# A change to a kernel

A Trainium2 kernel in Tile. Each change is traced through the code before it is run; then its result is given, and at the end why.

## The inputs

From the reference program:

~~~python
D_MODEL = 1024
BATCH = 1
SEQ = 256
DEPTH = 2
N_MEM = 256
D_FF = 2816
EPS = 1e-6
GLA_HEADS = 4
GLA_DK = D_MODEL // 2 // GLA_HEADS
GLA_DV = D_MODEL // GLA_HEADS
GLA_GATE_RANK = 16
GLA_GATE_TAU = 16.0
GLA_CHUNK = 64
MLA_HEADS = 8
MLA_Q_RANK = 384
MLA_KV_RANK = 256
MLA_NOPE = 128
MLA_ROPE = 64
MLA_DV = 128
ROPE_BASE = 10000.0
Q_BLOCK = 128
MEM_HEADS = 4
MEM_DH = 128
MEM_Q_WIDTH = MEM_HEADS * MEM_DH
MIX_WIDTH = D_MODEL + MEM_Q_WIDTH
GLA_WIDTHS = (GLA_HEADS * GLA_DK, GLA_HEADS * GLA_DK, GLA_HEADS * GLA_DV,
              GLA_GATE_RANK, GLA_HEADS * GLA_DV, MEM_Q_WIDTH)
GLA_IN = sum(GLA_WIDTHS)
GLA_SPLITS = tuple(int(c) for c in np.cumsum(GLA_WIDTHS)[:-1])
MLA_WIDTHS = (MLA_Q_RANK, MLA_KV_RANK, MLA_ROPE, MEM_Q_WIDTH)
MLA_IN = sum(MLA_WIDTHS)
MLA_SPLITS = tuple(int(c) for c in np.cumsum(MLA_WIDTHS)[:-1])
N_GLA = (DEPTH + 1) // 2
N_MLA = DEPTH // 2
RET_HEADS = 4
RET_QK_DIM = 128
RET_V_DIM = 256
MLSTM_HEADS = 4
MLSTM_QK_DIM = 128
def setup_inputs(seed=0):
    out = dict(first_inputs(seed))
    for name, value in second_inputs(seed + 1).items():
        if name != "x":
            out[name + "_2"] = value
    return out
def setup_inputs(seed=0):
    import zlib
    import numpy as np
    out = dict(_drawn_inputs(seed))
    spreads = {}
    factors = {'ffn1_norm': 3.849,
     'ffn2_norm': 5.106,
     'mix_norm': 2.693,
     'mem_norm': 8.0,
     'memq_norm': 8.0,
     'memk_norm': 8.0,
     'gla_b_alpha': 2.801,
     'gla_out_norm': 5.767,
     'mla_q_norm': 8.0,
     'mla_kv_norm': 8.0,
     'mla_qn_norm': 8.0,
     'mla_qr_norm': 8.0,
     'mla_kn_norm': 8.0,
     'mla_kr_norm': 8.0,
     'b_merge_2': 8.0,
     'conv_b_2': 8.0,
     'ret_norm_g_2': 26.29,
     'mlstm_norm_g_2': 190.991}
    for name, (base, spread) in spreads.items():
        noise = np.random.default_rng([zlib.crc32(name.encode()), seed]).standard_normal(out[name].shape)
        drawn = base * np.exp(spread * noise) if base else spread * noise
        out[name] = __import__('jax').numpy.asarray(drawn.astype(out[name].dtype))
    for name, factor in factors.items():
        out[name] = (out[name] * factor).astype(out[name].dtype)
    return out
~~~

## The kernel

This version passes the check below. Parts that the changes do not touch are left out, as marked.

~~~python
import math
from collections import deque
from contextlib import ExitStack
import numpy as np
import concourse.bass as bass
import concourse.tile as tile
from concourse import mybir
F32 = mybir.dt.float32
F32R = mybir.dt.float32r
I32 = mybir.dt.int32
AF = mybir.ActivationFunctionType
ALU = mybir.AluOpType
AX = mybir.AxisListType
PSUM = bass.MemoryType.PSUM
P = 128
T = 256
D = 1024
KD = D // P
DFF = 2816
KF = DFF // P
# ... lines 21 to 28 stand in the diff
    a = w.reshape(kt // nk, nk, P, f // fw, fw).transpose(3, 0, 2, 1, 4)
    return np.ascontiguousarray(a).reshape(-1, P, nk * fw)
# ... lines 31 to 35 left out
def zero_pad(w, n):
    return np.concatenate([w, np.zeros((w.shape[0], n - w.shape[1]), w.dtype)], axis=1)
# ... lines 38 to 45 left out
def constants():
# ... lines 47 to 55 left out
    same = (r[:, None] // 64) == (r[None, :] // 64)
# ... lines 57 to 74 left out
    lg = np.log(f(1) - f(2) ** (f(-5) - np.arange(NH, dtype=f))).astype(f)
# ... lines 76 to 82 left out
def arrays_of(a):
# ... lines 84 to 88 left out
    def put(name, m):
        off[name] = (sum(v.shape[1] for v in vec), m.shape[1])
        vec.append(m.astype(np.float32, copy=False))
# ... lines 92 to 172 left out
def build(tc, I, out, off, upto=None, dbg=None):
    nc = tc.nc
    ctx = ExitStack()
    with ctx:
        cst = ctx.enter_context(tc.tile_pool(name="cst", bufs=1))
        rawp = ctx.enter_context(tc.tile_pool(name="rawp", bufs=3))
        hlp = ctx.enter_context(tc.tile_pool(name="hlp", bufs=3))
        ap = ctx.enter_context(tc.tile_pool(name="ap", bufs=1))
        pp = ctx.enter_context(tc.tile_pool(name="pp", bufs=4, space=PSUM))
        ctx.enter_context(tc.manual_schedule())
        uid = [0]
        def nm(s):
            uid[0] += 1
            return f"{s}_{uid[0]}"
        BUFS = {"k1": 43, "k2": 8, "k4": 11, "sm": 24, "sx": 5}
        def tl(shape, tag, dt=F32, name="t"):
            return ap.tile(shape, dt, tag=tag, name=nm(name), bufs=BUFS[tag])
        def k1(name="t", dt=F32):
            return tl([P, T], "k1", dt, name)
        def k2(name="t", dt=F32):
            return tl([P, 2, T], "k2", dt, name)
        def k4(name="t", dt=F32):
# ... lines 195 to 211 stand in the diff
        def add(o, a, b):
            tt(o, a, b, ALU.add)
# ... lines 214 to 221 stand in the diff
                nc.vector.tensor_scalar(out=o, in0=a, scalar1=s1, scalar2=s2, op0=op0, op1=op1)
        def dump(name, aps):
            if dbg is None or name not in dbg:
# ... lines 225 to 239 left out
        S = stream
# ... lines 241 to 245 left out
                t = rawp.tile([P, 2048], F32, tag="raw", name=nm("raw"))
# ... lines 247 to 270 left out
        def get(name):
            i = S.pos
            assert order[i][0] == name, (order[i], name)
            pump(99)
            while S.prepped <= min(i + PREP, len(order) - 1):
                S.todo.extend(pieces(S.prepped))
                if S.prepped < i + PREP:
                    pump(99)
                S.prepped += 1
            load_to(i + PREP + LOAD)
            S.pos += 1
            S.units = 0
            return S.hl.pop(i)
        def unit(n=1):
# ... lines 285 to 311 stand in the diff
                if self in groups:
                    groups.remove(self)
                return False
# ... lines 315 to 349 stand in the diff
            mm(o, wh, xl, start=False, stop=stop, skip_group_check=True)
        def dense(name, kt, rhs, evac, nk, fw, per=2, last=999):
            nf = fw // P
            while left(name, last):
                f0 = order[S.pos][1] // (kt // nk) * nf
                if nk == kt:
                    hi, lo = get(name)
                    for fb in range(0, nf, per):
                        o = acc()
# ... lines 359 to 368 left out
                else:
                    os = [acc() for _ in range((nf + 1) // 2)]
                    for kc in range(kt // nk):
                        hi, lo = get(name)
                        end = kc == kt // nk - 1
                        if end:
                            steps = [(b, f, j) for b in range(len(os)) for f in range(2 * b, min(nf, 2 * b + 2)) for j in range(nk)]
                        else:
                            steps = [(f // 2, f, j) for j in range(nk) for f in range(nf)]
# ... lines 378 to 406 left out
        def split(src, scale=None, w=T, name="x"):
# ... lines 408 to 415 left out
        C = {}
# ... lines 417 to 428 left out
        for n in CONST_NAMES:
            C[n] = cst.tile(list(I["c_" + n].shape), I32 if n == "gmask" else F32, name="c_" + n)
# ... lines 431 to 444 left out
        zrow = cst.tile([4, T], F32, name="zrow")
        nc.gpsimd.memset(zrow, 0.0)
# ... lines 447 to 452 stand in the diff
            act(o, o, AF.Exp, scale=-0.5)
            if tmp is not None:
                v, a = tmp
                ts(v, sq, 1.0 / n, ALU.mult, 1e-5 if eps is eps5 else 1e-6, ALU.add)
                act(a, o, AF.Square)
                mul(v, v, a)
                ts(v, v, -0.5, ALU.mult, 1.5, ALU.add)
                mul(o, o, v)
        class Rms:
            def __init__(self):
                self.s = None
# ... lines 464 to 467 left out
            def sum(self, q):
                if self.s is None:
                    self.s = q
                else:
                    add(self.s, self.s, q)
            def add(self, x):
# ... lines 474 to 508 left out
        def ffn1(which, i, xhl, rms, done):
            a = hidden_tiles()
            st = {}
            def evac(f, n, o):
# ... lines 513 to 515 left out
                else:
                    if "r" not in st:
                        st["r"] = rms.r()
                        st["r05"] = k1("r05")
                        ts(st["r05"], st["r"], 0.5, ALU.mult)
                    hidden_pair(a, (j // 2) * 2, 2, v2(st["g"]), v2(o), st["r"])
# ... lines 522 to 528 stand in the diff
                add(xs[f], xs[f], t)
                done(f)
            dense(f"dn{which}_{i}", KF, rhs4(a), down, 11, P)
        def next_rms(gname):
            rms = Rms()
            xhl = [None] * KD
            wait = []
            def done(f):
# ... lines 537 to 543 left out
                wait.append(rest)
                if len(wait) > 1 or f == KD - 1:
                    wait.pop(0)()
                if f == KD - 1 and wait:
                    wait.pop(0)()
# ... lines 549 to 552 left out
        def next_plain():
            xhl = [None] * KD
            def done(f):
# ... lines 556 to 561 left out
        def mem_parts(i):
            rms = Rms() if Mem.r is None else None
            Mem.hl = [None] * KD
            x = []
            def load(j):
                if j < 4:
# ... lines 568 to 583 stand in the diff
                Mem.rc = cst.tile([P, 2], F32, name="mem_rc")
                act(Mem.rc, rms.col())
        mem_rhs = lambda k: need(Mem.hl, k)
        def mem_keys(i):
            Mem.k = k4("memk")
            Mem.normed, Mem.v = False, None
            def evac(f, n, o):
                while Mem.r is None:
                    groups[0].step(True)
                mul(Mem.k[:, f:f + n], v2(o, n), bc(Mem.r, n))
            dense(f"mk_{i}", KD, mem_rhs, evac, KD, 256)
        def row_sums(p, c, q, rhs=None):
            n = 1 if rhs is None else rhs.shape[1]
            for b in range(2):
                mm(p[:, c + b * n:c + b * n + n], q[:, b * P:(b + 1) * P], ones[:, 0:1] if rhs is None else rhs, start=True, stop=True)
        def spread_cols(p, r):
            for j in range(r.shape[1]):
                mm(p[:, j * P:(j + 1) * P], r[:, j:j + 1].to_broadcast([P, P]), C["ident"], start=True, stop=True)
        def mem_key_norm(i):
            g = small(1)
# ... lines 604 to 622 stand in the diff
            v = [k2("memv") for _ in range(2)]
            def evac(f, tb, o):
                act(flat(v[tb]), o, scale=Mem.rc[:, tb:tb + 1])
            dense_tok(f"mv_{i}", KD, mem_rhs, evac, 4, 512)
            Mem.v = v
# ... lines 628 to 634 stand in the diff
            rq = small(8)
            st0 = {}
# ... lines 637 to 649 stand in the diff
                def scores():
                    p = ps()
                    for tb in range(2):
                        mm(p[:, tb * T:(tb + 1) * T], q[:, h, tb * P:(tb + 1) * P], Mem.k[:, h], start=True, stop=True)
# ... lines 654 to 660 stand in the diff
                        act(e[:, tb], p[:, tb], AF.Exp, scale=r[:, tb:tb + 1], bias=mx[:, tb:tb + 1], accum=sm_[:, tb:tb + 1])
# ... lines 662 to 668 stand in the diff
                    e = st.pop("e")
                    p = transposes([e[:, tb, mb * P:(mb + 1) * P] for mb in range(2) for tb in range(2)])
                    w = st["w"] = k2("pt")
                    act(flat(w), p)
                def value():
                    w = st.pop("w")
                    p = ps()
                    for mb in range(2):
# ... lines 677 to 685 stand in the diff
            for a in range(2):
                p = ps()
                for j in range(2):
                    h = 2 * a + j
                    mm(p[:, j * T:(j + 1) * T], sel[32:48, h], al[32:48, :], start=True, stop=True)
# ... lines 691 to 710 stand in the diff
            G["eq"], G["ek"], G["ei"], G["el"] = (k4(n) for n in ("eq", "ek", "ei", "el"))
            for at, e1, e2 in ((31, "eq", "ek"), (63, "el", "ei")):
                d = k4("d")
                for a in range(2):
                    s = slice(2 * a, 2 * a + 2)
                    c = slice(8 * a, 8 * a + 8)
                    tt(d[:, s].rearrange("p h (c t) -> p (h c) t", t=64), bch[:, c],
# ... lines 718 to 737 stand in the diff
            for a in range(2):
                p = ps()
                for j in range(2):
                    for b in range(2):
                        s = slice(b * P, b * P + P)
                        c = (2 * j + b) * P
# ... lines 744 to 753 stand in the diff
            st = {}
            def update():
                kt = G["kt"][:, h]
                dec = G["dec"]
                a, b = ps(), ps()
# ... lines 759 to 766 left out
            def out():
                pt = G["p"][:, h]
# ... lines 769 to 784 left out
            def stat():
# ... lines 786 to 789 left out
            def norm():
                t = st["o"]
                mul(t, t, bc(st.pop("r"), 2))
            def gated():
                t = st.pop("o")
                for j in range(2):
# ... lines 796 to 804 stand in the diff
                hi, lo = get(f"woa_{i}")
# ... lines 806 to 813 left out
            for b, o in enumerate(os):
# ... lines 815 to 822 left out
                for f in range(2):
                    add(xs[2 * b + f], xs[2 * b + f], o[:, f * T:(f + 1) * T])
                    done(2 * b + f)
                unit()
        def gla_layer(i, xhl, rms, done):
            G = {}
# ... lines 829 to 831 left out
            def e_a(f, n, o):
                st["r"] = rms.r()
# ... lines 834 to 841 stand in the diff
                if f < 4:
                    stt(G["q"][:, f:f + n], v2(o, n), P ** -0.5, bc(st["r"], n), ALU.mult, ALU.mult)
                else:
                    mul(G["k"][:, f - 4:f - 4 + n], v2(o, n), bc(st["r"], n))
            dense("g_qk", KD, rhs, e_qk, KD, 256)
            drain()
# ... lines 848 to 854 stand in the diff
            def e_v(f, tb, o):
                act(flat(v[tb][:, 2 * f:2 * f + 2]), o, scale=st["rc"][:, tb:tb + 1])
            class outm:
                pass
# ... lines 859 to 872 stand in the diff
                act(g, g, AF.Silu)
            exp_tables()
            st["gate"] = True
            mem_values(i)
            w_out(i, Both(mix, mo), done)
            drain()
        class Both:
            def __init__(self, a, b):
                self.a, self.b = a, b
            def __getitem__(self, k):
                return self.a[k] if k < 8 else self.b[k - 8]
        def mla_layer(i, xhl, rms, done):
            st = {}
            rhs = lambda k: xhl[k]
            ckv, cq = [None] * 2, [None] * 3
            kvhl, qhl = [None] * 2, [None] * 3
            krope = [k1("krope") for _ in range(2)]
# ... lines 890 to 917 stand in the diff
                for j in range(2):
                    ts(krope[j], x, C["parity"][:, j:j + 1], ALU.mult)
                st["krope"] = True
            def e_c(f, n, o):
                if f == 0:
                    st["r"] = rms.r()
                for j in range(n):
                    t = k1("c")
                    mul(t, o[:, j * T:(j + 1) * T], st["r"])
                    if f + j < 2:
# ... lines 928 to 940 stand in the diff
                mul(qm[:, f:f + n], v2(o, n), bc(st["r"], n))
            dense("qm_1", KD, rhs, e_qm, KD, 256, last=1)
            kn = [k4("kn") for _ in range(2)]
# ... lines 944 to 946 left out
            def e_uk(f, c, o):
# ... lines 948 to 951 left out
                def gen():
                    p = ps()
                    for j in range(2):
# ... lines 955 to 966 stand in the diff
            qn, qro = [k4("qn") for _ in range(2)], k4("qro")
            pc = ps("qcol")
            rq = small(32)
            qdone, rdone = [None] * 8, [None] * 4
            def e_uq(f, n, o):
                q = k2("qsq")
                if f < 4:
                    x, w = k2("qr"), k2("sw")
# ... lines 975 to 980 left out
                def gen():
                    for j in range(2):
                        if f < 4:
                            for b in range(2):
                                c = 2 * (f + j) + 8 * b
                                mm(pc[:, c:c + 2], q[:, j, b * P:(b + 1) * P], C["parity"], start=True, stop=True)
                        else:
# ... lines 988 to 994 stand in the diff
                    if f in (6, 10):
# ... lines 996 to 1002 stand in the diff
                hs = {}
                q, k, qx, kx = qn[h // 4][:, h % 4], kn[h // 4][:, h % 4], qro[:, h // 2], krope[h % 2]
                b = (slice(0, P), slice(P, 3 * P))
                def scores():
                    p, p2 = ps(), ps()
                    mm(p[:, :P], q[:, :P], k[:, :P], start=True, stop=True)
                    mm(p[:, P:3 * P], q[:, P:], k, start=True, stop=True)
                    mm(p2[:, :P], qx[:, :P], kx[:, :P], start=True, stop=True)
                    mm(p2[:, P:3 * P], qx[:, P:], kx, start=True, stop=True)
                    e = hs["e"] = flat(k2("e"))
                    for j in range(2):
                        c = 16 + 2 * h + j
                        stt(e[:, b[j]], p[:, b[j]], rq[:, c:c + 1], C["cmask"][:, b[j]], ALU.mult, ALU.add)
                    for j in range(2):
                        c = h + 8 * j
# ... lines 1018 to 1031 stand in the diff
                    e = hs.pop("e")
                    p = transposes([e[:, j * P:(j + 1) * P] for j in range(3)])
                    w = hs["w"] = flat(k2("pt"))
                    act(w[:, :3 * P], p[:, :3 * P])
                def value():
                    w = hs.pop("w")
                    p = ps()
                    hh = slice((h % 2) * P, (h % 2) * P + P)
                    v = st["v"]
                    mm(p[:, :T], v[0][:, h // 2, hh], w[:, :T], start=True, stop=False)
# ... lines 1042 to 1054 stand in the diff
            dense_tok("m_uv", 2, lambda k: kvhl[k], e_v, 2, 1024)
            st["v"] = v
# ... lines 1057 to 1066 stand in the diff
        def centered(v):
            def evac(f, tb, o):
                m = small(2)
                t = v[tb][:, 2 * f:2 * f + 2]
                for j in range(2):
                    act(t[:, j], o[:, j * T:(j + 1) * T], accum=m[:, j:j + 1])
                ts(m, m, -1.0 / T, ALU.mult)
                for j in range(2):
                    ts(t[:, j], t[:, j], m[:, j:j + 1], ALU.add)
# ... lines 1076 to 1088 left out
        def gated(h, st, g, gate, put):
# ... lines 1090 to 1095 left out
        def retention_head(h, q, k, v, gate, g, put, has_v, ready):
            st = {}
            def scores():
# ... lines 1099 to 1102 left out
                mul(flat(w)[:, :T], p[:, :T], C["dect"][:, h])
                mul(flat(w)[:, T:3 * P], p[:, T:3 * P], C["dect"][:, h, :P])
# ... lines 1105 to 1107 left out
            def stat():
                p = ps()
# ... lines 1110 to 1118 stand in the diff
            def row():
                return k1("row")[0:4]
            f, e = row(), row()
            act(f, z[32:36])
            act(e, f, AF.Abs)
            act(e, e, AF.Exp, scale=-1.0)
            act(e, e, AF.Ln, bias=one[0:4])
            stt(f, f, 0.0, e, ALU.min, ALU.subtract)
# ... lines 1127 to 1144 stand in the diff
            scale = P ** -0.5
            def spread():
                p = ps()
                mm(p, sel[0:4, h], G["row"], start=True, stop=True)
                c = G["col"]
                d = st["D"] = k2("D")
                d = flat(d)
                stt(d[:, :T], p[:, :T], c[:, h:h + 1], C["kqmask"], ALU.subtract, ALU.add)
                stt(d[:, T:3 * P], p[:, P:T], c[:, 4 + h:5 + h], C["kqmask"][:, :P], ALU.subtract, ALU.add)
# ... lines 1154 to 1156 left out
            def scores():
# ... lines 1158 to 1162 left out
            def out():
# ... lines 1164 to 1171 left out
                act(em, em, AF.Square, scale=NORM_EPS ** 0.5)
            def stat():
                p = ps()
                mm(p[:, :T], ones256, st.pop("q")[:, 0], start=True, stop=True)
                r = st["r"] = st.pop("em")
                add(r, r, p[:, :T])
# ... lines 1178 to 1186 stand in the diff
            def __init__(self, g, b):
                self.g, self.b = g, b
                self.s1 = self.s2 = None
                self.hl = [None] * KD
            def add(self, f, y):
                x = xs[f]
                stt(x, x, ALPHA, y, ALU.mult, ALU.add)
# ... lines 1194 to 1241 left out
        def mix_layer(i, xhl, ln):
            rhs = lambda k: xhl[k]
            rot = [k4("rot") for _ in range(2)]
            K = {"rot": 0}
            def e_rot(f, n, o):
# ... lines 1247 to 1251 left out
                mul(t, x, bc(C["tcos"], 2))
# ... lines 1253 to 1261 stand in the diff
                t[:] = [k4(name) for _ in range(2)]
# ... lines 1263 to 1267 left out
            oret = [(k4("oh", F32R), k4("ol", F32R)) for _ in range(2)]
            def put_ret(h, o):
                hi, lo = oret[h // 2]
                q = 2 * (h % 2)
                act(hi[:, q:q + 2], o)
# ... lines 1273 to 1279 stand in the diff
                    d = part(dst, f, n)
                    if b is None:
                        act(d, v2(o))
                    else:
                        for j in range(n):
                            act(d[:, j], o[:, j * T:(j + 1) * T], AF.Identity, bias=col(f"s_bm{i}", b + f + j))
                return evac
            dense(f"s_rg{i}", KD, rhs, e_raw(rg), KD, 256)
            for t in rg:
# ... lines 1289 to 1295 stand in the diff
                t = [mqk[(f + j) // 4][:, (f + j) % 4] for j in range(n)]
                for j in range(n):
                    act(t[j], x[j], AF.Identity, scale=col(f"s_cw{i}3", f + j), bias=col(f"s_conv_b{i}", f + j))
                for d in range(1, 4):
                    for j in range(n):
                        stt(t[j][:, d:], x[j][:, :T - d], col(f"s_cw{i}{3 - d}", f + j), t[j][:, d:], ALU.mult, ALU.add)
            dense(f"s_mqk{i}", KD, rhs, e_conv, KD, 256)
            ret.finish()
            G = {}
            def e_if(f, n, o):
                z = k1("z")
                act(z, o[:, :T], AF.Identity, bias=col(f"s_bif{i}"))
# ... lines 1308 to 1321 stand in the diff
            pair(mo, "mo")
            dense(f"s_mo{i}", KD, rhs, e_raw(mo), KD, 256)
            for t in mo:
                act(t, t, AF.Sigmoid)
            K["mo"] = True
# ... lines 1327 to 1368 left out
        xhl, rms, done = next_rms("ffn1_norm0")
# ... lines 1370 to 1375 left out
        S.prepped = 1
# ... lines 1377 to 1381 left out
        S.prepped = 2
# ... lines 1383 to 1386 left out
        xhl, rms, _ = nxt
# ... lines 1388 to 1391 left out
        xhl, rms, _ = nxt
# ... lines 1393 to 1396 left out
        xhl, rms, _ = nxt
# ... lines 1398 to 1401 left out
        xhl, rms, _ = nxt
# ... lines 1403 to 1406 left out
        xhl, rms, _ = nxt
# ... lines 1408 to 1422 left out
def kernel(**inputs):
# ... lines 1424 to 1427 left out
    I = {n: nc.dram_tensor(n, a.shape, mybir.dt.from_np(a.dtype), kind="ExternalInput").ap() for n, a in arrays.items()}
# ... lines 1429 to 1434 left out
~~~

## The check

Each version is built for the chip and then run in the instruction-level simulator with its race detector on. The run must end, and the outputs must be finite and agree with the reference within bounds. A version can fail by a data race, a semaphore race, a deadlock, NaN or inf, wrong values, a read of memory that it has not written, or a refusal by the build. The simulator fills memory that was never written with NaN and refuses most reads of bytes that still belong to an earlier tile. Tile gives a tile its slot at its first write; tiles of one tag take their slots in the order in which the code first writes them, while other ready work may be reordered; a deadlock over slots is found when the kernel is built.

## Change 1, to the kernel above

~~~diff
--- before.py
+++ after.py
@@ -21,8 +21,8 @@
 NH = 4
 ALPHA = 4.0 ** 0.25
 NORM_EPS = 1e-5
-RATE = {"gates": 0.7, "prod": 0.8, "gmem": 0.6, "gla": 0.6, "parts1": 1.0, "mla": 0.8, "mmem": 0.6,
-        "ret": 0.9, "retg": 0.15, "mls": 0.6}
+AHEAD = 0.0
+BEHIND = 1.5
 def pack(w, nk, fw):
     k, f = w.shape
     kt = k // P
@@ -195,17 +195,75 @@
             return tl([P, 4, T], "k4", dt, name)
         def small(n, name="s"):
             return tl([P, n], "sm" if n <= 8 else "sx", F32, name)
+        class Clock:
+            free = {"PE": 0.0, "ACT": 0.0, "DVE": 0.0}
+            done = {}
+            used = {}
+            end = 0.0
+        def parts(a):
+            n, (row, *free) = a.tensor.name, a.ap
+            o = a.offset % row[0]
+            return [(n, j) for j in range(o // T, (o + sum(s * (k - 1) for s, k in free)) // T + 1)]
+        def took(engine, cost, outs, ins):
+            t = Clock.free[engine]
+            for a in ins:
+                for k in parts(a):
+                    t = max(t, Clock.done.get(k, 0.0) + 0.13)
+            for a in outs:
+                t = max(t, Clock.used.get(a.tensor.name, 0.0) + 0.13)
+            t += cost
+            Clock.free[engine] = t
+            for a in outs:
+                for k in parts(a):
+                    Clock.done[k] = t
+            Clock.end = max(Clock.end, t)
+            return t
+        def is_ap(a):
+            return hasattr(a, "tensor")
+        def mm(o, w, x, start, stop, skip_group_check=False):
+            nc.tensor.matmul(o, w, x, start=start, stop=stop, skip_group_check=skip_group_check)
+            n = x.free_size()
+            fast = w.dtype == F32R and n >= 256
+            took("PE", max(0.0025 + n / 2400, 0.025) * (1 if fast else 4), [o], [w, x])
+        def transpose(o, i, ident):
+            nc.tensor.transpose(o, i, ident)
+            took("PE", 0.11, [o], [i])
+        def on_act(o, i, extra=()):
+            t = took("ACT", 0.1 + i.free_size() / 1200, [o], [i, *extra])
+            free_bank(i, t)
+        def on_dve(o, *ins):
+            t = took("DVE", 0.07 + max(a.free_size() for a in ins) / 960, [o], ins)
+            for a in ins:
+                free_bank(a, t)
+        def free_bank(a, t):
+            b = bank.get(a.tensor.name)
+            if b is not None:
+                b[0] = max(b[0], t)
+        bank = {}
+        rings = {"acc": deque([[0.0] for _ in range(4)]), "ps": deque([[0.0] for _ in range(4)])}
+        def psum(tag, name):
+            t = pp.tile([P, 512], F32, tag=tag, name=nm(name))
+            b = rings[tag].popleft()
+            Clock.used[t.tensor.name] = b[0]
+            b = [b[0]]
+            bank[t.tensor.name] = b
+            rings[tag].append(b)
+            return t
         def acc(name="acc"):
-            return pp.tile([P, 512], F32, tag="acc", name=nm(name))
+            return psum("acc", name)
         def ps(name="ps"):
-            return pp.tile([P, 512], F32, tag="ps", name=nm(name))
-        mm = nc.tensor.matmul
+            return psum("ps", name)
         def act(o, i, func=AF.Copy, scale=1.0, bias=0.0, accum=None):
+            on_act(o, i, [a for a in (scale, bias) if is_ap(a)])
+            if accum is not None:
+                for k in parts(accum):
+                    Clock.done[k] = Clock.free["ACT"]
             if accum is None:
                 nc.scalar.activation(o, i, func, scale=scale, bias=bias)
             else:
                 nc.scalar.activation(o, i, func, scale=scale, bias=bias, accum_out=accum)
         def tt(o, a, b, op):
+            on_dve(o, a, b)
             nc.vector.tensor_tensor(out=o, in0=a, in1=b, op=op)
         def mul(o, a, b):
             tt(o, a, b, ALU.mult)
@@ -214,8 +272,19 @@
         def sub(o, a, b):
             tt(o, a, b, ALU.subtract)
         def stt(o, a, s, b, op0, op1):
+            on_dve(o, a, b, *([s] if is_ap(s) else []))
             nc.vector.scalar_tensor_tensor(out=o, in0=a, scalar=s, in1=b, op0=op0, op1=op1)
+        def scan(o, a, b, init, op0, op1):
+            nc.vector.tensor_tensor_scan(o, a, b, init, op0, op1)
+            on_dve(o, a, b)
+        def reduce_max(o, a):
+            nc.vector.tensor_reduce(out=o, in_=a, axis=AX.X, op=ALU.max)
+            on_dve(o, a)
+        def reciprocal(o, a):
+            nc.vector.reciprocal(o, a)
+            on_dve(o, a)
         def ts(o, a, s1, op0, s2=None, op1=None):
+            on_dve(o, a, *[s for s in (s1, s2) if is_ap(s)])
             if s2 is None:
                 nc.vector.tensor_scalar(out=o, in0=a, scalar1=s1, scalar2=None, op0=op0)
             else:
@@ -285,27 +354,26 @@
             S.units += n
             if S.units % 4 < n and not S.quiet:
                 pump()
-            S.all += n
-            if S.all % 4 < n:
-                tick()
+            tick()
         def left(name, last=999):
             return S.pos < len(order) and order[S.pos][0] == name and order[S.pos][1] < last
         class Group:
-            def __init__(self, tasks, rate, delay, active):
-                self.tasks = [[t, 0] for t in tasks]
-                self.rate, self.active, self.credit = rate, active, 0.0
-                self.start = clock[0] + delay
+            def __init__(self, tasks, active):
+                self.tasks = [[t, 0.0, None] for t in tasks]
+                self.active = active
                 groups.append(self)
             def step(self, force=False):
                 while self.tasks:
+                    now = Clock.free["PE"] + AHEAD
                     able = [t for t in self.tasks[:self.active]
-                            if (t[1]() if callable(t[1]) else force or t[1] <= clock[0])]
+                            if (t[2] is None or t[2]()) and (force or t[1] <= now)]
                     if not able:
                         return False
-                    t = min(able, key=lambda t: 0 if callable(t[1]) else t[1]) if force else able[0]
+                    t = min(able, key=lambda t: t[1]) if force else able[0]
+                    Clock.end = 0.0
                     try:
-                        w = next(t[0])
-                        t[1] = w if callable(w) else clock[0] + (2 if w is None else w)
+                        t[2] = next(t[0])
+                        t[1] = Clock.end
                         return True
                     except StopIteration:
                         self.tasks.remove(t)
@@ -315,35 +383,26 @@
             def finish(self):
                 while self.tasks:
                     if not self.step(True) and self.tasks:
-                        for g in groups:
-                            if g is not self and g.step(True):
-                                break
-                        else:
-                            assert False, "tasks wait for each other"
+                        assert any(g is not self and g.step(True) for g in list(groups)), "tasks wait for each other"
         groups = []
-        clock = [0]
-        def fill(tasks, rate, delay=0, active=9):
-            return Group(tasks if isinstance(tasks, list) else [tasks], rate, delay, active)
+        def fill(tasks, active=9):
+            return Group(tasks if isinstance(tasks, list) else [tasks], active)
         def tick():
-            clock[0] += 1
             for g in list(groups):
-                if clock[0] < g.start:
-                    continue
-                g.credit = min(g.credit + g.rate, max(1.0, g.rate))
-                while g.credit >= 1.0 and g.step():
-                    g.credit -= 1.0
+                if max(Clock.free["ACT"], Clock.free["DVE"]) > Clock.free["PE"] + BEHIND:
+                    return
+                g.step()
         def drain():
             while groups:
                 groups[0].finish()
         def need(x, k):
             while x[k] is None:
-                if not any(g.step(True) for g in list(groups)):
-                    assert False, "nothing brings it"
+                assert any(g.step(True) for g in list(groups)), "nothing brings it"
             return x[k]
         def seq(*steps):
-            for f, w in steps:
+            for f in steps:
                 f()
-                yield w
+                yield
         def three(o, wh, wl, xh, xl, start, stop):
             mm(o, wh, xh, start=start, stop=False, skip_group_check=True)
             mm(o, wl, xh, start=False, stop=False, skip_group_check=True)
@@ -447,6 +506,7 @@
         orow = cst.tile([4, T], F32, name="orow")
         nc.gpsimd.memset(orow, 1.0)
         def exp_tables():
+            Clock.free["ACT"] += 2.6
             nc.scalar.preload_act_table_set("natural_log_exp_and_others")
         def rsq(o, sq, n, eps, tmp=None):
             act(o, sq, AF.Ln, scale=1.0 / n, bias=eps)
@@ -522,7 +582,7 @@
             dense(f"gu{which}_{i}", KD, lambda k: xhl[k], evac, KD, 256)
             exp_tables()
             if which == 1 and i == 0:
-                fill(mem_parts(i), 0.3)
+                fill(mem_parts(i))
             def down(f, n, o):
                 t = k1("t")
                 mul(t, o[:, :T], st["r05"])
@@ -568,16 +628,16 @@
                     x.append(k2("mem"))
                     nc.gpsimd.dma_start(x[j], I["mem"][:, 2 * j:2 * j + 2])
             load(0)
-            yield 3
+            yield
             for j in range(4):
                 load(j + 1)
                 for f in (2 * j, 2 * j + 1):
                     Mem.hl[f] = split(x[j][:, f % 2], col(f"mem_norm{i}", f))
                     if rms:
                         rms.add(x[j][:, f % 2])
-                    yield 1
+                    yield
             if rms:
-                yield 2
+                yield
                 r = rms.r()
                 Mem.r = cst.tile([P, T], F32, name="mem_r")
                 act(Mem.r, r)
@@ -604,19 +664,19 @@
             mul(g, col(f"memq_norm{i}"), col(f"memk_norm{i}"))
             q = k4("hsq")
             act(q, Mem.k, AF.Square)
-            yield 2
+            yield
             p = ps()
             for h in range(4):
                 row_sums(p, 2 * h, q[:, h])
             r = small(8)
             rsq(r, p[:, :8], P, eps6, (small(8), small(8)))
-            yield 2
+            yield
             for a in range(0, 4, 2):
                 x = Mem.k[:, a:a + 2]
                 p = ps()
                 spread_cols(p, r[:, 2 * a:2 * a + 4])
                 stt(x, x, g, v2(p), ALU.mult, ALU.mult)
-                yield 1
+                yield
             Mem.normed = True
         def mem_values(i):
             Mem.v = None
@@ -628,7 +688,7 @@
         def transposes(srcs):
             p = ps()
             for j, a in enumerate(srcs):
-                nc.tensor.transpose(p[:, j * P:(j + 1) * P], a, C["ident"])
+                transpose(p[:, j * P:(j + 1) * P], a, C["ident"])
             return p
         def mem_attention(q, outhl):
             scale = P ** -0.5
@@ -637,13 +697,13 @@
             def norms():
                 s = k4("qsq")
                 act(s, q, AF.Square)
-                yield 2
+                yield
                 p = ps()
                 for h in range(4):
                     row_sums(p, 2 * h, s[:, h])
                 rsq(rq, p[:, :8], P, eps6, (small(8), small(8)))
                 ts(rq, rq, scale, ALU.mult)
-                yield 2
+                yield
                 st0["r"] = True
             def head(h):
                 st = {}
@@ -654,7 +714,7 @@
                     p = v2(p)
                     r = rq[:, 2 * h:2 * h + 2]
                     mx, sm_ = small(2), small(2)
-                    nc.vector.tensor_reduce(out=mx, in_=p, axis=AX.X, op=ALU.max)
+                    reduce_max(mx, p)
                     stt(mx, mx, -1.0, r, ALU.mult, ALU.mult)
                     e = st["e"] = k2("e")
                     for tb in range(2):
@@ -662,7 +722,7 @@
                     st["s"] = sm_
                 def share():
                     e, sm_ = st["e"], st.pop("s")
-                    nc.vector.reciprocal(sm_, sm_)
+                    reciprocal(sm_, sm_)
                     for tb in range(2):
                         ts(e[:, tb], e[:, tb], sm_[:, tb:tb + 1], ALU.mult)
                 def flip():
@@ -677,9 +737,9 @@
                         mm(p[:, :T], flat(Mem.v[mb])[:, h * P:(h + 1) * P], w[:, mb], start=mb == 0, stop=mb == 1)
                     outhl[h] = split(p[:, :T])
                 yield lambda: "r" in st0 and Mem.normed
-                yield from seq((scores, 1), (share, 2), (flip, 2))
+                yield from seq(scores, share, flip)
                 yield lambda: Mem.v is not None
-                yield from seq((value, 0))
+                yield from seq(value)
             return [norms()] + [head(h) for h in range(4)]
         def gla_gates(al, G):
             lg = G["lg"] = k4("lg")
@@ -691,20 +751,20 @@
                 for j in range(2):
                     h = 2 * a + j
                     act(lg[:, h], p[:, j * T:(j + 1) * T], AF.Identity, bias=col("g_b", h))
-                yield 1
+                yield
             e = k4("e")
             b = G["b"] = k4("b")
             for a in range(2):
                 s = slice(2 * a, 2 * a + 2)
                 act(e[:, s], lg[:, s], AF.Abs)
                 act(e[:, s], e[:, s], AF.Exp, scale=-1.0)
-                yield 1
+                yield
                 act(e[:, s], e[:, s], AF.Ln, bias=one)
-                yield 1
+                yield
                 stt(lg[:, s], lg[:, s], 0.0, e[:, s], ALU.min, ALU.subtract)
                 for h in (2 * a, 2 * a + 1):
-                    nc.vector.tensor_tensor_scan(b[:, h], C["start64"], lg[:, h], 0.0, ALU.mult, ALU.add)
-                yield 1
+                    scan(b[:, h], C["start64"], lg[:, h], 0.0, ALU.mult, ALU.add)
+                yield
             bch = b.rearrange("p h (c t) -> p (h c) t", t=64)
             dec = G["dec"] = small(16)
             act(dec, bch[:, :, 63], AF.Exp, scale=1.0 / 16)
@@ -718,20 +778,20 @@
                        bch[:, c, at:at + 1].to_broadcast([P, 8, 64]), ALU.subtract)
                     if at == 31:
                         act(G["eq"][:, s], d[:, s], AF.Exp, scale=1.0 / 16)
-                        yield 1
+                        yield
                         act(G["ek"][:, s], d[:, s], AF.Exp, scale=-1.0 / 16)
                     else:
                         act(G["el"][:, s], d[:, s], AF.Exp, scale=-1.0 / 16)
-                        yield 1
+                        yield
                         act(G["ei"][:, s], b[:, s], AF.Exp, scale=1.0 / 16)
-                    yield 1
+                    yield
         def gla_products(G):
             q, k = G.pop("q"), G.pop("k")
             for n, x in (("eq", q), ("ek", k), ("el", k), ("ei", q)):
                 for a in range(2):
                     s = slice(2 * a, 2 * a + 2)
                     mul(G[n][:, s], G[n][:, s], x[:, s])
-                    yield 1
+                    yield
             del q, k
             pt, kt = k4("gp"), k4("kt")
             nc.gpsimd.memset(pt, 0.0)
@@ -744,10 +804,11 @@
                         mm(p[:, c:c + P], G["ek"][:, 2 * a + j, s], G["eq"][:, 2 * a + j, s], start=True, stop=True)
                 nc.vector.copy_predicated(pt[:, 2 * a:2 * a + 2].rearrange("p n (b t) -> p (n b) t", t=P),
                                           bc(C["gmask"], 4), p.rearrange("p (n t) -> p n t", t=P))
-                yield 1
+                on_dve(pt[:, 2 * a:2 * a + 2], p)
+                yield
                 p = transposes([G["el"][:, 2 * a + j, b * P:(b + 1) * P] for j in range(2) for b in range(2)])
                 act(flat(kt[:, 2 * a:2 * a + 2]), p)
-                yield 1
+                yield
             del G["ek"], G["eq"], G["el"]
             G["p"], G["kt"] = pt, kt
         def gla_head(h, G, v, gate, ready, put):
@@ -796,9 +857,9 @@
                     f = 2 * h + j
                     stt(t[:, j], t[:, j], col("g_norm", j), gate[f // 4][:, f % 4], ALU.mult, ALU.mult)
                     put(f, t[:, j])
-            yield from seq((update, 2), (out, 2), (stat, 2), (norm, 1))
+            yield from seq(update, out, stat, norm)
             yield ready
-            yield from seq((gated, 0))
+            yield from seq(gated)
         def w_out(i, mixhl, done):
             os = [acc() for _ in range(4)]
             for kc in range(3):
@@ -834,8 +895,8 @@
                 st["rc"] = rms.col()
                 al = k1("al")
                 mul(al, o[:, :T], st["r"])
-                fill(gla_gates(al, G), RATE["gates"], 2)
-            fill(mem_key_norm(i), 0.5, 1)
+                fill(gla_gates(al, G))
+            fill(mem_key_norm(i))
             dense("g_a", KD, rhs, e_a, KD, P)
             G["q"], G["k"] = k4("q"), k4("k")
             def e_qk(f, n, o):
@@ -848,7 +909,7 @@
             qm = k4("qm")
             def e_qm(f, n, o):
                 mul(qm[:, f:f + n], v2(o, n), bc(st["r"], n))
-            fill(gla_products(G), RATE["prod"])
+            fill(gla_products(G))
             dense("qm_0", KD, rhs, e_qm, KD, 256)
             mix = [None] * 12
             v = [k4("v") for _ in range(2)]
@@ -859,14 +920,14 @@
             mo = [None] * 4
             dense_tok("g_v", KD, rhs, e_v, 4, 512)
             drain()
-            fill(mem_attention(qm, mo), RATE["gmem"], 1, 3)
+            fill(mem_attention(qm, mo), 4)
             del qm
             gate = [k4("gate") for _ in range(2)]
             def e_r(f, n, o):
                 mul(gate[f // 4][:, f % 4:f % 4 + n], v2(o, n), bc(st["r"], n))
             def put(f, o):
                 mix[f] = split(o)
-            fill([gla_head(h, G, v, gate, lambda: "gate" in st, put) for h in range(4)], RATE["gla"], 1, 3)
+            fill([gla_head(h, G, v, gate, lambda: "gate" in st, put) for h in range(4)], 3)
             del v
             dense("g_r", KD, rhs, e_r, KD, 256)
             for g in gate:
@@ -890,28 +951,28 @@
             kvr, qr = Rms(), Rms()
             def latent(x, rm, g, outs):
                 r = rm.r(len(x) * P)
-                yield 2
+                yield
                 for j, t in enumerate(x):
                     stt(t, t, col(g, j), r, ALU.mult, ALU.mult)
                     outs[j] = split(t)
-                    yield 0
+                    yield
             def rope(x, w, n, out):
                 act(w[0:64], x[64:128])
                 act(w[64:128], x[0:64])
                 mul(x, x, bc(C["rcos"], n))
-                yield 1
+                yield
                 mul(w, w, bc(C["rsin"], n))
                 add(out, x, w)
-                yield 1
+                yield
             def key_rope(x):
                 q = k1("sq")
                 act(q, x, AF.Square)
-                yield 1
+                yield
                 p = ps()
                 mm(p[:, :T], C["block64"], q, start=True, stop=True)
                 r = k1("r")
                 rsq(r, p[:, :T], 64, eps6, (k1(), k1()))
-                yield 1
+                yield
                 stt(x, x, col("m_krn"), r, ALU.mult, ALU.mult)
                 x3 = x.unsqueeze(1)
                 yield from rope(x3, k1("sw").unsqueeze(1), 1, x3)
@@ -928,13 +989,13 @@
                         ckv[f + j] = t
                         kvr.add(t)
                     elif f + j == 2:
-                        fill(latent(ckv, kvr, "m_kvn", kvhl), 1, 2)
-                        fill(key_rope(t), 0.5, 4)
+                        fill(latent(ckv, kvr, "m_kvn", kvhl))
+                        fill(key_rope(t))
                     else:
                         cq[f + j - 3] = t
                         qr.add(t)
                 if f == 4:
-                    fill(latent(cq, qr, "m_qn", qhl), 1, 2)
+                    fill(latent(cq, qr, "m_qn", qhl))
             dense("m_c", KD, rhs, e_c, KD, 256)
             qm = k4("qm")
             def e_qm(f, n, o):
@@ -955,12 +1016,12 @@
                         row_sums(p, 2 * j, q[:, j])
                     r = small(4)
                     rsq(r, p[:, :4], P, eps6, (small(4), small(4)))
-                    yield 2
+                    yield
                     p = ps()
                     spread_cols(p, r)
                     stt(t, t, gk, v2(p), ALU.mult, ALU.mult)
                     kdone[f] = kdone[f + 1] = True
-                fill(gen(), 1, 1)
+                fill(gen())
             dense("m_uk", 2, lambda k: need(kvhl, k), e_uk, 2, 1024)
             dense("qm_1", KD, rhs, e_qm, KD, 256)
             del xhl, rhs
@@ -988,7 +1049,7 @@
                             row_sums(pc, 16 + 2 * (f - 4 + j), q[:, j])
                     if f < 4:
                         yield from rope(x, w, 2, qro[:, f:f + 2])
-                    yield 1
+                    yield
                     if f == 2:
                         rsq(rq[:, :16], pc[:, :16], 64, eps6, (small(16), small(16)))
                         rdone[:] = [True] * 4
@@ -996,7 +1057,7 @@
                         s = slice(4 + 2 * f, 12 + 2 * f)
                         rsq(rq[:, s], pc[:, s], P, eps6, (small(8), small(8)))
                         qdone[f - 6:f - 2] = [True] * 4
-                fill(gen(), 1, 1)
+                fill(gen())
             scale = 192 ** -0.5
             mix = [None] * 12
             def head(h):
@@ -1018,14 +1079,14 @@
                         stt(e[:, b[j]], p2[:, b[j]], rq[:, c:c + 1], e[:, b[j]], ALU.mult, ALU.add)
                     mx, sm_ = small(2), small(2)
                     for j in range(2):
-                        nc.vector.tensor_reduce(out=mx[:, j:j + 1], in_=e[:, b[j]], axis=AX.X, op=ALU.max)
+                        reduce_max(mx[:, j:j + 1], e[:, b[j]])
                     ts(mx, mx, -scale, ALU.mult)
                     for j in range(2):
                         act(e[:, b[j]], e[:, b[j]], AF.Exp, scale=scale, bias=mx[:, j:j + 1], accum=sm_[:, j:j + 1])
                     hs["s"] = sm_
                 def share():
                     e, sm_ = hs["e"], hs.pop("s")
-                    nc.vector.reciprocal(sm_, sm_)
+                    reciprocal(sm_, sm_)
                     for j in range(2):
                         ts(e[:, b[j]], e[:, b[j]], sm_[:, j:j + 1], ALU.mult)
                 def flip():
@@ -1042,13 +1103,13 @@
                     mm(p[:, P:T], v[1][:, h // 2, hh], w[:, T:3 * P], start=False, stop=True)
                     mix[h] = split(p[:, :T])
                 yield lambda: "krope" in st and kdone[h] and rdone[h // 2] and qdone[h]
-                yield from seq((scores, 2), (share, 2), (flip, 2))
+                yield from seq(scores, share, flip)
                 yield lambda: "v" in st
-                yield from seq((value, 0))
+                yield from seq(value)
             uq_rhs = lambda k: need(qhl, k)
             dense("m_uq", 3, uq_rhs, e_uq, 3, 512, last=2)
-            parts = fill(mem_parts(i), RATE["parts1"])
-            fill([head(h) for h in range(8)], RATE["mla"], 0, 4)
+            parts = fill(mem_parts(i))
+            fill([head(h) for h in range(8)], 3)
             v = [k4("v") for _ in range(2)]
             def e_v(f, tb, o):
                 act(flat(v[tb][:, 2 * f:2 * f + 2]), o)
@@ -1057,10 +1118,10 @@
             del v
             parts.finish()
             mem_keys(i)
-            fill(mem_key_norm(i), 0.5, 1)
+            fill(mem_key_norm(i))
             dense("m_uq", 3, uq_rhs, e_uq, 3, 512)
             mo = [None] * 4
-            fill(mem_attention(qm, mo), RATE["mmem"], 1, 3)
+            fill(mem_attention(qm, mo), 4)
             mem_values(i)
             w_out(i, Both(mix, mo), done)
             drain()
@@ -1110,9 +1171,9 @@
                 mm(p[:, :T], ones256, st.pop("q")[:, 0], start=True, stop=True)
                 r = st["r"] = k1("ro")
                 rsq(r, p[:, :T], 1, eps5)
-            yield from seq((scores, 1))
+            yield from seq(scores)
             yield has_v
-            yield from seq((out, 2), (stat, 2))
+            yield from seq(out, stat)
             yield ready
             gated(h, st, g, gate, put)
         def mlstm_gates(z, G):
@@ -1127,18 +1188,18 @@
             w = G["row"] = flat(k2("row"))[0:4]
             M, bM = w[:, :T], w[:, T:]
             b, a = row(), row()
-            nc.vector.tensor_tensor_scan(b, orow, f, 0.0, ALU.mult, ALU.add)
-            yield 1
+            scan(b, orow, f, 0.0, ALU.mult, ALU.add)
+            yield
             sub(a, z[0:4], b)
-            nc.vector.tensor_tensor_scan(M, zrow, a, 0.0, ALU.add, ALU.max)
+            scan(M, zrow, a, 0.0, ALU.add, ALU.max)
             add(bM, M, b)
-            yield 1
+            yield
             p = ps()
             for j in range(2):
-                nc.tensor.transpose(p[:, 4 * j:4 * j + 4], a[:, j * P:(j + 1) * P], C["ident"][0:4, 0:4])
+                transpose(p[:, 4 * j:4 * j + 4], a[:, j * P:(j + 1) * P], C["ident"][0:4, 0:4])
             c = small(8)
             ts(c, p[:, :8], 1.0, ALU.mult)
-            yield 1
+            yield
             G["col"] = c
         def mlstm_head(h, G, q, k, v, gate, g, put, has_v, ready):
             st = {}
@@ -1178,9 +1239,9 @@
                 act(r, r, AF.Ln)
                 act(r, r, AF.Exp, scale=-0.5)
             yield lambda: "col" in G
-            yield from seq((spread, 1), (scores, 1))
+            yield from seq(spread, scores)
             yield has_v
-            yield from seq((out, 2), (stat, 2))
+            yield from seq(out, stat)
             yield ready
             gated(h, st, g, gate, put)
         class Ln:
@@ -1253,9 +1314,9 @@
                 def gen():
                     mul(w, w, bc(C["tsin"], 2))
                     add(t, t, w)
-                    yield 1
+                    yield
                     K["rot"] += 1
-                fill(gen(), 0.5, 1)
+                fill(gen())
             dense(f"s_rqk{i}", KD, rhs, e_rot, 2, 1024)
             rv, rg, mqk, mv, mo, ga, gb = ([None, None] for _ in range(7))
             def pair(t, name):
@@ -1273,7 +1334,7 @@
                 sub(lo[:, q:q + 2], o, hi[:, q:q + 2].bitcast(F32))
             always = lambda: True
             ret = fill([retention_head(h, rot[0][:, h], rot[1][:, h], rv, rg, f"s_ret_norm_g{i}", put_ret, always,
-                                       lambda: "rg" in K) for h in range(4)], RATE["ret"], 0, 4)
+                                       lambda: "rg" in K) for h in range(4)])
             pair(rg, "rg")
             def e_raw(dst, b=None):
                 def evac(f, n, o):
@@ -1289,7 +1350,6 @@
                 act(t, t, AF.Silu)
             exp_tables()
             K["rg"] = True
-            ret.rate = RATE["retg"]
             pair(mqk, "mqk")
             def e_conv(f, n, o):
                 x = [o[:, j * T:(j + 1) * T] for j in range(n)]
@@ -1308,14 +1368,14 @@
                 for t in mqk:
                     act(t, t, AF.Silu)
                 exp_tables()
-                fill(mlstm_gates(z, G), 0.5, 1)
+                fill(mlstm_gates(z, G))
             dense(f"s_if{i}", KD, rhs, e_if, KD, P)
             oml = [None] * KD
             def put_ml(h, o):
                 for j in range(2):
                     oml[2 * h + j] = split(o[:, j])
             fill([mlstm_head(h, G, mqk[0][:, h], mqk[1][:, h], mv, mo, f"s_mlstm_norm_g{i}", put_ml,
-                             lambda: "mv" in K, lambda: "mo" in K) for h in range(4)], RATE["mls"], 2, 4)
+                             lambda: "mv" in K, lambda: "mo" in K) for h in range(4)])
             pair(mv, "mv")
             dense_tok(f"s_mv{i}", KD, rhs, centered(mv), 4, 512)
             K["mv"] = True
~~~

### Trace

1. Hunks in order.
   - `RATE` goes; `AHEAD = 0.0` and `BEHIND = 1.5` come.
   - A Python `Clock` with `parts`, `took`, `on_act`, `on_dve`, `free_bank` and `psum` is added. `mm` and `transpose` are wrapped. Tags "acc" and "ps" keep four [P, 512] tiles each.
   - `act`, `tt`, `stt` and `ts` gain bookkeeping; `scan`, `reduce_max` and `reciprocal` wrap existing instructions.
   - `Group`, `fill`, `tick`, `finish`, `need` and `seq` change, so the issue order of background work changes.
   - `exp_tables` adds 2.6 to the ACT clock.
   - Numeric yields become bare yields and `fill` calls lose rate and delay. Active counts: memory attention 3 to 4, MLA heads 4 to 3, GLA heads stay 3, retention and mLSTM 4 to the default 9 over four tasks.

2. Are the emitted instructions altered? `nc.tensor.matmul(o, w, x, start=start, stop=stop, skip_group_check=skip_group_check)` passes what the alias passed, and the printed calls use only those keywords. `scan`, `reduce_max` and `reciprocal` carry the old operands. No operand, dtype, start flag or shape differs, so engine legality and PSUM accumulation within a group stay put.

3. Can the bookkeeping raise in Python? `parts` unpacks `a.ap` as a partition pair and free pairs. For a [P, 512] tile this is [512, 128], [1, 512]: `o` is 0, the last index 511, so parts 0 and 1. For `r[:, j:j + 1].to_broadcast([P, P])` the free step is 0, giving one part. For a [P, 1] tile the row step is 1 and `offset % 1` is 0. Float scalars are filtered by `is_ap`. `bank` and `rings` are defined below `on_act` but before any call. In `mla_layer`, `parts = fill(mem_parts(i))` is local to that function, so `act` still reaches the outer `parts`.

4. Do old yield values survive? `t[2] = next(t[0])` is later called if not None, so a number would raise. Every printed generator that yielded 0, 1, 2 or 3 now yields nothing; condition yields remain lambdas or `ready`/`has_v`. `seq(value)` and `seq(gated)` pass bare functions and `for f in steps: f()` accepts them. Every printed `fill` call matches `fill(tasks, active=9)`.

5. Can groups overtake each other where a later one sets a flag for an earlier one? In `e_uq`, the generator with f = 2 sets `rdone[:] = [True] * 4`, although `qro[:, 0:2]` is written by the f = 0 generator.
   - Each group starts with `t[1] = 0.0`, and `tick` visits groups in creation order, so f = 0 takes its first step no later than f = 2.
   - After a step, `t[1] = Clock.end`. Both generators run the same engines in the same step and engine clocks only grow, so the later one never has the smaller time. Whenever f = 2 is able at a stage, f = 0 is able too and comes first.
   - The `BEHIND` exit returns from the loop, skipping later groups, never earlier ones. `need` also walks groups in order.
   The same ordering covers f = 4 before f = 6 and f = 8 before f = 10, whose `qdone` flags rest on columns of `pc`. This closes.

6. Do retention heads read `rot` before the generator adds the sine part? The four rotation groups are created before `ret = fill(...)` and are able at once. One tick performs `mul(w, ...)` and `add(t, t, w)` before the retention group is reached. What else guards `K["rot"]` stands in omitted lines, but within a tick the group order puts the add first.

7. Flags elsewhere: memory heads wait on `"r" in st0 and Mem.normed`, then `Mem.v is not None`; MLA heads on `krope`, `kdone`, `rdone`, `qdone`, then `v`; mLSTM heads on `"col" in G`, set after `row` is complete. `gla_products` is filled after `drain()`, so `G["eq"]` exists. No dropped delay carried one of these dependencies alone.

8. Can the Python scheduler stall? With `active` 3, MLA heads 0 to 2 wait for `v`, which the foreground `m_uv` pass produces. Heads beyond 3 need the second `m_uq` pass, also foreground. `parts.finish()` forces `mem_parts`, which has no condition. `drain` falls back on other groups. An unforced tick may do nothing for a time, but `need`, `finish` and `drain` force progress.

9. Tag "k2" has eight slots; does a fourth memory head overflow it in the GLA layer? Four heads may each hold `w` until `Mem.v` is set, and three GLA heads may each hold `st["o"]` until the gate: seven. `mem_values` then writes two `memv` tiles, which would make nine.
   - After `st["gate"] = True`, ACT is ahead by two Silu passes of about 0.95 each plus 2.6, so ticks pause until PE gains roughly 3 µs.
   - The `mv_` pass is 2 × 8 × 3 matmuls, N = 512, about 0.216 each, near 10 µs. With `nk` 4 over `KD` 8 the evacuations come in the second chunk.
   - That leaves several microseconds of ticks, each stepping the GLA group once; three `gated` steps release the three `o` tiles before `memv` is written.
   The margin is positive by estimate, not by a hard bound.

10. The same tag in the MLA layer: three MLA heads with an `e` or `w`, four memory heads with one each, two `memv`: nine at worst. `v` is set by then, so the MLA heads' `w` is released by PE matmuls in `value`, and `e` by PE transposes in `flip`. Neither release needs the blocked ACT write itself. Only the four memory `w` tiles truly await `memv`, leaving four slots. During `mem_parts` the four `mem` tiles plus three `w` make seven, below the earlier eight with four heads.

11. PSUM "ps": apart from `pc` and the two tiles of `Ln`, each tile's accesses lie within one step. In MLA three remain beside `pc`, and `scores` takes two. The other "ps" tiles are filled and read before control returns, so no interleaving leaves one of their banks waiting on later code. Tile orders accesses to the same bank between engines, so no collision is opened.

12. Weighing: no operand, sync edge or data dependency is lost, so races and wrong values are unsupported. The remaining fault would be a slot deadlock on "k2" from the new issue order, possible but not shown. The riskiest new access is the first write `act(flat(v[tb]), o, scale=Mem.rc[:, tb:tb + 1])` with four memory heads holding `w`; the line bearing on it is `fill([gla_head(...) for h in range(4)], 3)` together with the ticks inside the `mv_` pass. A pass is the forecast, with some residue on a deadlock.

Verdict before the run: it passes the check (chance of passing: 70 in 100).

### Result

The version deadlocked.

~~~text
DeadlockException: Deadlock detected!
Tile memv_445_3788 (needed by I-3846, InstActivation from kernel.py::262) is waiting for a slot of tag 'k2' of pool 'ap' (bufs=8); all of that tag's slots are held by e_435_3670, o_394_3420, o_425_3635, o_444_3775, osq_443_3774, pt_406_3512, pt_416_3595, pt_441_3757.
Tile raw_454_3830 (needed by I-3831, InstDMACopy from kernel.py::322) is waiting for a slot of tag 'raw' of pool 'rawp' (bufs=3); all of that tag's slots are held by raw_413_3567, raw_438_3695, raw_451_3794.
If the tiles on a line above must be live at the same time, raise bufs= for their tag or give some of them another tag.
  line 1490, in kernel: with tile.TileContext(nc) as tc:
~~~

## Trying a fix

The message's first line stops `memv_445_3788`, written by I-3846, on tag 'k2': bufs=8, all held. They are three GLA outputs (`o_394`, `o_425`, `o_444`), `osq_443`, three memory `pt` tiles and `e_435`, likely the fourth memory head's. The second line, `raw_454_3830`, is likely backed up behind it. Step 9 counted seven and trusted ticks inside the `mv_` pass; `tick` returns while ACT leads by `BEHIND`, and the Silu passes plus `exp_tables` give it that lead, so the releasing steps come too late. Memory heads park until `Mem.v` is set, so the fix is to issue the GLA heads before `memv`. Going back to three memory heads leaves seven holders and two `memv`: nine. The MLA layer has the same shape, three heads plus four plus two, and gets the same ordering.

~~~diff
--- before.py
+++ after.py
@@ -928,5 +928,5 @@
             def put(f, o):
                 mix[f] = split(o)
-            fill([gla_head(h, G, v, gate, lambda: "gate" in st, put) for h in range(4)], 3)
+            heads = fill([gla_head(h, G, v, gate, lambda: "gate" in st, put) for h in range(4)], 3)
             del v
             dense("g_r", KD, rhs, e_r, KD, 256)
@@ -935,4 +935,5 @@
             exp_tables()
             st["gate"] = True
+            heads.finish()
             mem_values(i)
             w_out(i, Both(mix, mo), done)
@@ -1110,5 +1111,5 @@
             dense("m_uq", 3, uq_rhs, e_uq, 3, 512, last=2)
             parts = fill(mem_parts(i))
-            fill([head(h) for h in range(8)], 3)
+            heads = fill([head(h) for h in range(8)], 3)
             v = [k4("v") for _ in range(2)]
             def e_v(f, tb, o):
@@ -1123,4 +1124,5 @@
             mo = [None] * 4
             fill(mem_attention(qm, mo), 4)
+            heads.finish()
             mem_values(i)
             w_out(i, Both(mix, mo), done)
~~~

Both layers issue every GLA or MLA head before `memv` is written. At most four memory tiles and two `memv` then need 'k2', six of eight. While GLA finishes, parked heads go first and free their `o` tiles, so the count should stay near eight. The new risk is 'k1': all eight head splits now sit beside `Mem.hl`, likely close to 43. A later k2 shortage in another layer may also have been hidden. A pass is more likely than not. Chance of passing: 69 in 100.

The patched version passed the check.

The run confirms that issuing the GLA heads before `memv` clears the deadlock in this check; it was not run on a chip. The patch cures the fault but gives up overlap of the remaining heads with the `mv_` pass. No run tested the MLA hunk alone. That `tick` held the releasing steps back because of the ACT lead is inferred, since no values of `Clock` are printed. The `o` tiles' GLA owner and the 'k1' splits were guesses at left-out lines.

## Why change 1 failed

The rule comes from the code: the tiles that parked tasks hold, plus those that the foreground must write before it wakes them, have to fit in the tag's slots, and whatever frees the rest must not wait for that write, directly or behind it in an engine's order. `mem_values` sets `Mem.v = v` only after its pass. Before the change, three active memory heads and ticks paced by `RATE`, which no modelled engine lead could stop, protected these lines, by pacing and not by a bound.

On a chip. The build stops while the instructions are being ordered, so no program exists and nothing reaches a chip.

The trace in hindsight. Step 9 found the right tag, most of the holders (it left out `osq`, and one memory head still held its `e`) and an over-count, "which would make nine", then dismissed it with an estimate from the kernel's own `Clock`, a margin positive "by estimate, not by a hard bound". `step` also requires `t[1] <= now`, and nothing forced `gated` before the `memv` write. The patched version supplies that force with `heads.finish()`.

Step 10 assumed that an `e` always frees itself because `flip` starts with PE transposes. Here `e_435_3670` was among the holders, so that reasoning is unsafe: the transposes have to be issued first. Step 8 checked only that the Python tasks progress, which does not cover slots. The patched version keeps four active memory heads and finishes the MLA heads before `mem_values(i)` too; whether that layer alone would have deadlocked was not run.

To carry over. When a change alters how many background tasks are active or what paces them, add up per tag the tiles each may hold across its waits or between its steps plus the tiles that the awaited foreground code must write. If the sum exceeds `bufs`, look for a line that forces the release first, since a modelled clock is not one.
